# A change to a kernel

A Trainium2 kernel in raw Bass for eight cores. Each change is traced through the code before it is run; then its result is given, and at the end why.

## The inputs

From the reference program:

~~~python
D_MODEL = 1024
BATCH = 8
SEQ = 4096
DEPTH = 1
DEC_BATCH = 128
DEC_SEQ = 1
HEAD_DIM = 64
SWA_HEADS = 8
SWA_KV_HEADS = 2
SWA_GROUP = SWA_HEADS // SWA_KV_HEADS
WINDOW = 128
SWA_BLOCK = WINDOW
N_MEM = 256
MEM_HEADS = 4
RNN_WIDTH = 256
RNN_BLOCKS = 4
RNN_BLOCK_DIM = RNN_WIDTH // RNN_BLOCKS
CONV_WIDTH = 4
RG_C = 8.0
D_FF = 2816
EPS = 1e-6
NEG = -1e30
Q_SWA = SWA_HEADS * HEAD_DIM
KV_SWA = SWA_KV_HEADS * HEAD_DIM
Q_MEM = MEM_HEADS * HEAD_DIM
D_IN = Q_SWA + 2 * KV_SWA + Q_MEM + 2 * RNN_WIDTH
D_MIX = Q_SWA + Q_MEM + RNN_WIDTH
IN_SPLITS = (Q_SWA, Q_SWA + KV_SWA, Q_SWA + 2 * KV_SWA, Q_SWA + 2 * KV_SWA + Q_MEM,
             Q_SWA + 2 * KV_SWA + Q_MEM + RNN_WIDTH)
def setup_inputs(seed: int = 0) -> dict:
    key = jax.random.key(seed)
    ks = jax.random.split(key, 40)
    nrm = lambda k, shape, scale=1.0: scale * jax.random.normal(k, shape, jnp.float32)
    gain = lambda k: 1.0 + nrm(k, (DEPTH, D_MODEL), 0.02)
    a_init = jax.random.uniform(ks[30], (DEPTH, RNN_WIDTH), jnp.float32, 0.9, 0.999)
    sig = a_init ** (1.0 / RG_C)
    rg_lambda = jnp.log(sig) - jnp.log1p(-sig)
    return {
        'x_prompt': nrm(ks[0], (BATCH, SEQ, D_MODEL)),
        'x_sample': nrm(ks[1], (DEC_BATCH, DEC_SEQ, D_MODEL)),
        'mem_prompt': nrm(ks[2], (BATCH, N_MEM, D_MODEL)),
        'cache_swa_k': nrm(ks[3], (DEPTH, DEC_BATCH, WINDOW, SWA_KV_HEADS, HEAD_DIM)),
        'cache_swa_v': nrm(ks[4], (DEPTH, DEC_BATCH, WINDOW, SWA_KV_HEADS, HEAD_DIM)),
        'cache_mem_k': nrm(ks[5], (DEPTH, DEC_BATCH, N_MEM, MEM_HEADS, HEAD_DIM)),
        'cache_mem_v': nrm(ks[6], (DEPTH, DEC_BATCH, N_MEM, MEM_HEADS, HEAD_DIM)),
        'state_conv': nrm(ks[7], (DEPTH, DEC_BATCH, CONV_WIDTH - 1, RNN_WIDTH)),
        'state_rglru_h': nrm(ks[8], (DEPTH, DEC_BATCH, RNN_WIDTH), 0.5),
        'ln_ffn1_pre': gain(ks[9]),
        'ln_ffn1_post': gain(ks[10]),
        'w_ffn1_in': nrm(ks[11], (DEPTH, D_MODEL, 2 * D_FF), D_MODEL ** -0.5),
        'w_ffn1_out': nrm(ks[12], (DEPTH, D_FF, D_MODEL), D_FF ** -0.5),
        'ln_mix_pre': gain(ks[13]),
        'ln_mix_post': gain(ks[14]),
        'w_in': nrm(ks[15], (DEPTH, D_MODEL, D_IN), D_MODEL ** -0.5),
        'w_out': nrm(ks[16], (DEPTH, D_MIX, D_MODEL), D_MIX ** -0.5),
        'swa_sinks': nrm(ks[17], (DEPTH, SWA_HEADS), 0.5),
        'conv_w': nrm(ks[18], (DEPTH, CONV_WIDTH, RNN_WIDTH), CONV_WIDTH ** -0.5),
        'conv_b': nrm(ks[19], (DEPTH, RNN_WIDTH), 0.01),
        'rg_wa': nrm(ks[20], (DEPTH, RNN_BLOCKS, RNN_BLOCK_DIM, RNN_BLOCK_DIM), RNN_BLOCK_DIM ** -0.5),
        'rg_ba': nrm(ks[21], (DEPTH, RNN_BLOCKS, RNN_BLOCK_DIM), 0.01),
        'rg_wx': nrm(ks[22], (DEPTH, RNN_BLOCKS, RNN_BLOCK_DIM, RNN_BLOCK_DIM), RNN_BLOCK_DIM ** -0.5),
        'rg_bx': nrm(ks[23], (DEPTH, RNN_BLOCKS, RNN_BLOCK_DIM), 0.01),
        'rg_lambda': rg_lambda,
        'ln_mem': gain(ks[24]),
        'w_mem_kv': nrm(ks[25], (DEPTH, D_MODEL, 2 * Q_MEM), D_MODEL ** -0.5),
        'ln_ffn2_pre': gain(ks[26]),
        'ln_ffn2_post': gain(ks[27]),
        'w_ffn2_in': nrm(ks[28], (DEPTH, D_MODEL, 2 * D_FF), D_MODEL ** -0.5),
        'w_ffn2_out': nrm(ks[29], (DEPTH, D_FF, D_MODEL), D_FF ** -0.5),
    }
~~~

## The kernel

This version passes the check below. Parts that the changes do not touch are left out, as marked.

~~~python
import numpy as np
import concourse.bass as bass
import concourse.mybir as mybir
from concourse.bass_utils import run_bass_kernel_spmd
F32 = mybir.dt.float32
BF16 = mybir.dt.bfloat16
AF = mybir.ActivationFunctionType
ALU = mybir.AluOpType
AX = mybir.AxisListType
D = 1024
T = 4096
DFF = 2816
NFC = 22
NT = 512
NTILES = T // NT
EPS = 1e-6
NEG = -1e30
NCORES = 8
DB = 16
S = NTILES
RING = 15
EARLY = 6
class Sig:
    def __init__(self, nc, name, book):
        self.sem = nc.alloc_semaphore(name)
        self.at = book.setdefault(name, {})
        self.counting = book["counting"]
        self.n = 0
        self.held = {}
    def then_inc(self, ins, key, by=1):
        ins.then_inc(self.sem, by)
        self.n += by
        assert not self.counting or key not in self.at, key
        self.at[key] = self.n
    def wait_ge(self, eng, key):
        if self.counting and key not in self.at:
            return
        v = self.at[key]
        if self.held.get(id(eng), 0) < v:
            self.held[id(eng)] = v
            eng.wait_ge(self.sem, v)
class Banks:
    def __init__(self):
        self.freed = {}
    def claim(self, pe, b, *freed_by):
        for sig, event in self.freed.get(b, ()):
            sig.wait_ge(pe, event)
        self.freed[b] = freed_by
        return b
def emit(nc, book):
    def din(name, shape):
        return nc.dram_tensor(name, shape, F32, kind="ExternalInput").ap()
    def dout(name, shape):
        return nc.dram_tensor(name, shape, F32, kind="ExternalOutput").ap()
# ... lines 55 to 82 left out
    def sb(name, shape, dt=F32):
        return nc.alloc_sbuf_tensor(name, shape, dt)
# ... lines 85 to 89 left out
    xn = [sb("xn%d" % i, [128, D], BF16) for i in range(2)]
    xnT = [sb("xnT%d" % i, [128, 8, NT], BF16) for i in range(2)]
# ... lines 92 to 108 left out
    P = sb("P", [128, 4, 256], BF16)
    PT = sb("PT", [128, 1024], BF16)
# ... lines 111 to 148 left out
    ps = nc.alloc_psum_tensor("ps", [128, 7, 512], F32)
    psb = nc.alloc_psum_tensor("psb", [128, 1024], BF16)
    def sig(name):
        s = Sig(nc, name, book)
        sigs[name] = s
        return s
# ... lines 155 to 160 left out
    rgc_dve = sig("rgc_dve")
    xs_in = sig("xs_in")
    x_in = [[sig("x_in%d%d" % (a, s)) for s in range(4)] for a in range(2)]
    y_out = [[sig("y_out%d%d" % (a, s)) for s in range(4)] for a in range(2)]
    x_s_in = sig("x_s_in")
    y_s_out = sig("y_s_out")
    slab_in = [sig("slab_in%d" % i) for i in range(RING)]
    cast_in = [sig("cast_in%d" % i) for i in range(RING)]
    scr_out = [sig("scr_out%d" % i) for i in range(4)]
    scr_made = [sig("scr_made%d" % i) for i in range(4)]
    ss_done = sig("ss_done")
    var_done = sig("var_done")
    rstd_done = sig("rstd_done")
    xn_done = sig("xn_done")
    tr_mm = sig("tr_mm")
    xnT_done = sig("xnT_done")
    gate_mm = sig("gate_mm")
    up_mm = sig("up_mm")
    gate_done = sig("gate_done")
    th_done = sig("th_done")
    up_done = sig("up_done")
    out_mm = sig("out_mm")
    slab_used = sig("slab_used")
    ytmp_done = sig("ytmp_done")
    res_done = sig("res_done")
    proj_mm = sig("proj_mm")
    proj_act = sig("proj_act")
    proj_dve = sig("proj_dve")
    hist = sig("hist")
    qk_mm = sig("qk_mm")
    max_done = sig("max_done")
# ... lines 192 to 210 left out
    def f_points(fi, ti):
        return [("F", fi, ti, t) for t in range(31)]
    POINTS = f_points(0, 0) + [("MEM", 0, 0, 0)] + [("MP", 0, 0, g) for g in range(16)]
    for ti in range(NTILES):
# ... lines 215 to 222 left out
    POINT_NO = {p: n for n, p in enumerate(POINTS)}
    AT = {p: [] for p in POINTS}
    def weave(slots, ti, qk_at, after, rnn_at):
        for u in range(12):
            for ev, d in zip(("pv", "pt", "nz", "qk"), after):
                AT[slots[qk_at[u] + d]].append((ev, ti, u))
        for c in range(2):
            for ev, d in zip(("cv", "ub", "rr", "ri", "sq", "iu", "sc", "so"), rnn_at[c]):
                AT[slots[d]].append((ev, ti, c))
    DENSE = ([0, 2, 4, 6, 9, 11, 13, 15, 18, 20, 22, 24], (4, 3, 1, 0), ((1, 3, 5, 7, 8, 9, 10, 12), (12, 13, 14, 16, 17, 19, 20, 21)))
    LOOSE = ([5 * u for u in range(12)], (5, 4, 1, 0), ((8, 9, 11, 12, 13, 16, 18, 21), (33, 34, 36, 37, 38, 41, 43, 46)))
    for ti in range(2):
        weave(f_points(0, ti + 1), ti, *DENSE)
    for ti in range(2, NTILES - 1):
        weave(f_points(1, ti - 1) + f_points(0, ti + 1), ti, *LOOSE)
    weave(f_points(1, NTILES - 2), NTILES - 1, *DENSE)
    def norm(square, scale, transpose, *key):
        AT[square].append(("pre",) + key)
        AT[scale].append(("px",) + key)
        AT[transpose].append(("tr",) + key)
    for ti in range(NTILES):
        after = ("MO", 0, ti - 1, 0) if ti else ("MEM", 0, 0, 0)
# ... lines 245 to 256 left out
        else:
            norm(("MO", 0, ti - 1, 1), ("MO", 0, ti - 1, 2), ("MO", 0, ti - 1, 3), "mx", ti, 3)
        for s in range(4):
            AT["MO", 0, ti, s + 1].append(("post", "mx", ti, s))
        if ti < NTILES - 1:
            mp = [("MP", 0, ti + 1, g) for g in range(16)]
            norm(("MO", 0, ti, 3), ("MO", 0, ti, 4), mp[2], "f2", ti, 0)
            norm(("MO", 0, ti, 4), mp[0], mp[4], "f2", ti, 1)
            norm(mp[0], mp[1], mp[7], "f2", ti, 2)
            norm(mp[2], mp[3], mp[10], "f2", ti, 3)
        else:
            for s in range(4):
                k = ("MO", 0, ti, min(s + 2, 4))
                norm(k, k, ("F", 1, ti, 0), "f2", ti, s)
        if ti < NTILES - 2:
            for s in range(4):
                norm(*[("F", 1, ti, 5 * s + d) for d in (2, 3, 6)], "f1", ti + 2, s)
    for s in range(2):
        k = ("F", 0, 0, 22 + 2 * s)
        norm(k, k, ("F", 0, 0, 24 + 2 * s), "mem", 0, s)
    AT["MO", 0, 0, 1].append(("sktr", 0))
    AT["MO", 0, 0, 2].append(("sktr", 1))
    AT["MO", 0, 0, 4].append(("sqk", 0))
    for j, g in enumerate([0, 3, 6, 7, 9, 10, 11, 13]):
        AT["MP", 0, 1, g].append(("smtr", j))
    for q, g in enumerate([6, 9, 11, 14]):
        AT["MP", 0, 1, g].append(("smqk", q))
    AT["MP", 0, 1, 1].append(("scv", 0))
    AT["MP", 0, 1, 4].append(("srg", 0))
    AT["MP", 0, 1, 14].append(("spt", 0))
    def tanh_gate(fi, ti):
        return ti > 0 if fi == 0 else 0 < ti < NTILES - 1
    XBUF = {("f1", 0): 0, ("mx", 0): 1, ("mem", 0): 0, ("f1", 1): 0}
    b = 1
    for ti in range(NTILES):
        if ti < NTILES - 1:
            XBUF["mx", ti + 1] = b
            b = 1 - b
        XBUF["f2", ti] = b
        b = 1 - b
        if ti < NTILES - 2:
            XBUF["f1", ti + 2] = b
            b = 1 - b
    SEQ = []
    def f_pieces(fi):
        return [("i", fi, m, h) for m in range(NFC // 2) for h in range(2)] + [("o", fi, j, 0) for j in range(NFC // 2)]
    SEQ += [(0, p) for p in f_pieces(0)] + [(0, ("w", 0, h, 0)) for h in range(2)] + [(0, ("m", 0, c, 0)) for c in range(6)]
    for ti in range(NTILES):
        if ti < NTILES - 1:
            SEQ += [(ti + 1, p) for p in f_pieces(0)]
        SEQ += [(ti, ("z", 0, j, 0)) for j in range(4)]
        if ti < NTILES - 1:
            SEQ += [(ti + 1, ("m", 0, c, 0)) for c in range(6)]
        if ti == 0:
            SEQ += [(0, ("sk", 0, 0, 0))] + [(0, ("mk", 0, q, 0)) for q in range(4)] + [(0, ("sv", 0, 0, 0))] + [(0, ("mv", 0, q, 0)) for q in range(4)]
        SEQ += [(ti, p) for p in f_pieces(1)]
    SEQ_NO = {k: n for n, k in enumerate(SEQ)}
    BEHIND = [("i", 1, m, h) for m in range(NFC // 2) for h in range(2)]
    DIRECT = {}
    for n, (ti, p) in enumerate(SEQ):
        if p not in DIRECT and p not in BEHIND:
            DIRECT[p] = n
    TOUCH = sorted(DIRECT.values())
    STORED = [p for p in DIRECT if p[0] in "iomz"]
    STORED_NO = {p: j for j, p in enumerate(STORED)}
    BEHIND_NO = {p: j for j, p in enumerate(BEHIND)}
    scratch = {p: nc.dram_tensor("scr_" + "_".join(map(str, p)), [128, 2048], BF16).ap() for p in STORED + BEHIND}
    def source(p):
        kind, fi, m, h = p
        if kind == "i":
            return w_ffn_in[fi][m, h]
        if kind == "o":
            return w_ffn_out[fi][m]
        if kind in ("sk", "sv"):
            return cache_swa_k if kind == "sk" else cache_swa_v
        return {"w": w_mem_kv, "m": w_in, "z": w_out, "mk": cache_mem_k, "mv": cache_mem_v}[kind][m]
    def landed(eng, n):
        (cast_in if n in TOUCH else slab_in)[place[n]].wait_ge(eng, n)
    def in_scratch(eng, p):
        if p in BEHIND_NO:
            scr_made[BEHIND_NO[p] % 4].wait_ge(eng, p)
        else:
            scr_out[STORED_NO[p] % 4].wait_ge(eng, p)
# ... lines 340 to 349 left out
    def load_point(n):
        o = preceding.get(n)
        return min(-1 if o is None else release[o][0] + 1, first_use.get(n, 0))
    def wait_place(eng, n):
        o = preceding.get(n)
        if o is None:
            return
        _, name, event = release[o]
        sigs[name].wait_ge(eng, event)
        if o in TOUCH and SEQ[o][1] in STORED_NO:
            in_scratch(eng, SEQ[o][1])
    def slab(ti, p):
        t = ring[place[SEQ_NO[ti, p]]]
        if p[0] in "iw":
            return t.rearrange("p (k f) -> p k f", k=4)
        if p[0] in "oz":
            return t.rearrange("p (k f) -> p k f", k=2)
        if p[0] == "m":
            return t.rearrange("p (k f) -> p k f", k=8)
        if p[0] in ("sk", "sv"):
            return t.rearrange("p (b f) -> p b f", b=DB)
        return t.rearrange("p (b m f) -> p b m f", b=4, m=2)
    pre_nos = book.setdefault("pre_nos", {})
    post_nos = book.setdefault("post_nos", {})
    def pre_no(key):
        return pre_nos.setdefault(key, len(pre_nos))
    def post_no(key):
        return post_nos.setdefault(key, len(post_nos))
    def pre_before(key, d):
        no = pre_no(key) - d
        for k, v in pre_nos.items():
            if v == no:
                return k
        return None
    def small3(kind, no):
        k = (2 * no + kind) % 32 * 3
        return [small[:, k + i:k + i + 1] for i in range(3)]
    def rows(ti):
        return DB if ti == S else 128
    def x_at(ti, s):
        return x_s[:] if ti == S else x_res[:, ti % 2, s, :]
    def x_of(key):
        kind, ti, s = key
        if kind == "mem" or (kind == "f1" and 0 < ti < S):
            return xs[:]
        return x_at(ti, s)
    GAIN = {"f1": 0, "mx": 1, "f2": 2}
    PRE_GAIN = GAIN | {"mem": 3}
    def halves(t):
        return t.rearrange("p (a b) -> p a b", a=2)
    def unit(u):
        return ("swa", u // 3, u % 3) if u % 3 < 2 else ("mem", u // 3, 0)
    def unit_chunks(u):
        kind, s, j = unit(u)
        return slice(2 * j, 2 * j + 2) if kind == "swa" else slice(4, 6)
    def first_block(ti, u):
        return unit(u)[0] == "swa" and ti == 0 and unit(u)[1] == 0
    MP_GROUPS = [("k", 0)] + [("v", s) for s in range(4)] + [("q", c) for c in range(4)] + [("qm", c) for c in range(2)] + \
                [("x", c) for c in range(2)] + [("g", c) for c in range(2)]
    def mp_piece(what, c):
        if what == "q":
            return c // 2, (c % 2) * 128
        if what in ("k", "v"):
            return 2, 0 if what == "k" else 128
        return {"qm": 3, "x": 4, "g": 5}[what], c * 128
    def mo_bank(ti, s):
        return s % 3 * 2 if ti != S and ti > 0 else s % 2 * 2
    def mp_bank(ti, g):
        return (g + 2) % 6 if ti > 1 else g % 4
    MP_LAST = {0: ("q", 1), 1: ("q", 3), 2: ("v", 3), 3: ("qm", 1), 4: ("x", 1), 5: ("g", 1)}
    S_COL = {("k", 0): 0}
# ... lines 421 to 424 left out
        S_COL["x", c] = 112 + c * 16
        S_COL["g", c] = 144 + c * 16
    def pe_program(pe):
        banks = Banks()
        now = [0]
        def wait_slab(ti, p):
            n = SEQ_NO[ti, p]
            first_use.setdefault(n, now[0])
            landed(pe, n)
        def done_with(ti, p, by, event):
            release[SEQ_NO[ti, p]] = (now[0], {id(s): k for k, s in sigs.items()}[id(by)], event)
        def transposes(kind, ti, s):
            key = (kind, ti, s)
            pn = rows(ti)
            no = pre_no(key)
            banks.claim(pe, "psb", (xnT_done, key))
            xn_done.wait_ge(pe, key)
            for kc in range(8):
                m = pe.transpose(out=psb[:, kc * 128:kc * 128 + pn], in_=xn[no % 2][0:pn, kc * 128:(kc + 1) * 128], identity=ident[0:pn, 0:pn])
            tr_mm.then_inc(m, key)
        def qk(ti, u):
            kind, s, j = unit(u)
            for b in (4, 5):
                banks.claim(pe, b, (exp_done, (ti, u, 3)))
            tc = slice(s * 128, (s + 1) * 128)
            if kind == "swa":
                if u == 0:
                    for c in range(4):
                        proj_act.wait_ge(pe, (("q", c), ti))
                    proj_act.wait_ge(pe, (("k", 0), ti))
                    hist.wait_ge(pe, ("k", ti))
                k0 = s * 128 + (128 if first_block(ti, u) else 0)
                m0 = 128 if first_block(ti, u) else 0
                for kv in range(2):
                    pe.matmul(ps[:, 4 + kv, 0:512 - m0], lhsT=ident[:], rhs=mask[:].rearrange("p a b c -> p (a b c)")[:, m0:512], start=True, stop=False)
                for cl in range(2):
                    for kv in range(2):
                        pr = slice(kv * 64, (kv + 1) * 64)
                        m = pe.matmul(ps[:, 4 + kv, cl * 256:cl * 256 + s * 128 + 256 - k0], lhsT=mixT[pr, 2 * j + cl, tc], rhs=kT[pr, k0:s * 128 + 256],
                                      start=False, stop=cl == 1)
            else:
                if u == 2:
                    for c in range(2):
                        proj_act.wait_ge(pe, (("qm", c), ti))
                for cm in range(2):
                    for pm in range(2):
                        pr = slice(pm * 64, (pm + 1) * 64)
                        m = pe.matmul(ps[:, 4 + pm, cm * 256:(cm + 1) * 256], lhsT=mixT[pr, 4 + cm, tc], rhs=mkT[pr, cm, :], start=True, stop=True)
            qk_mm.then_inc(m, (ti, u))
        def p_transposes(ti, u):
            banks.claim(pe, "psb", (pt_done, (ti, u)))
            nz_done.wait_ge(pe, (ti, u))
            for blk in range(1 if first_block(ti, u) else 2):
                for h in range(4):
                    m = pe.transpose(out=psb[:, (blk * 4 + h) * 128:(blk * 4 + h + 1) * 128], in_=P[:, h, blk * 128:(blk + 1) * 128], identity=ident[:])
            pt_mm.then_inc(m, (ti, u))
        def pv(ti, u):
# ... lines 482 to 503 left out
        def gate(ti, c, gi):
            banks.claim(pe, 6, (rg_act, (ti, c, gi)))
            ub_done.wait_ge(pe, (ti, c))
            m = pe.matmul(ps[:, 6, :], lhsT=wbd[:, gi, c, :], rhs=rg_ub[:], start=True, stop=True)
            rg_mm.then_inc(m, (ti, c, gi))
        def s_key_transposes(i):
            p = ("sk", 0, 0, 0)
            wait_slab(0, p)
            banks.claim(pe, "psb", (s_act, ("kT", i)))
            for l in range(8):
                m = pe.transpose(out=psb[:, l * 128:(l + 1) * 128], in_=slab(0, p)[:, i * 8 + l, :], identity=ident[:])
            s_mm.then_inc(m, ("kT", i))
            if i == 1:
                done_with(0, p, s_mm, ("kT", 1))
        def s_qk():
            banks.claim(pe, 4, (s_act, "exp"))
            s_act.wait_ge(pe, ("kT", 1))
            s_pool.wait_ge(pe, "q_ex")
            proj_act.wait_ge(pe, (("k", 0), S))
            for bi in range(DB):
                pe.matmul(ps[:, 4, 0:128], lhsT=q_ex[:, bi, :], rhs=kT_all[:, bi, :], start=bi == 0, stop=bi == DB - 1)
            for bi in range(DB):
                m = pe.matmul(ps[:, 4, 128:129], lhsT=q_ex[:, bi, :], rhs=kT_s[:, bi:bi + 1], start=bi == 0, stop=bi == DB - 1)
            s_mm.then_inc(m, "qk")
        def s_mem_transposes(j):
            p = ("mk", 0, j // 2, 0)
            wait_slab(0, p)
            banks.claim(pe, "psb", (s_dve, ("mkT", j)))
            for l in range(2):
                for cm in range(2):
                    for mc in range(2):
                        k = l * 4 + cm * 2 + mc
                        m = pe.transpose(out=psb[:, k * 128:(k + 1) * 128], in_=slab(0, p)[:, (j % 2) * 2 + l, mc, cm * 128:(cm + 1) * 128], identity=ident[:])
            s_mm.then_inc(m, ("mkT", j))
            if j % 2:
                done_with(0, p, s_mm, ("mkT", j))
        def s_mem_qk(q):
            if q == 0:
                banks.claim(pe, 6, (s_act, "mexp"))
                s_pool.wait_ge(pe, "qm_ex")
            s_dve.wait_ge(pe, ("mkT", 2 * q + 1))
            t = mkT4[q % 2].rearrange("p (b c k) -> p b c k", b=4, c=2)
            for l in range(4):
                for cm in range(2):
                    bi = q * 4 + l
                    m = pe.matmul(ps[0:64, 6, 0:256], lhsT=qm_ex[:, cm, bi, :], rhs=t[:, l, cm, :], start=bi + cm == 0, stop=bi == DB - 1 and cm == 1)
            s_mm.then_inc(m, ("mqk", q))
        def s_p_transposes():
            banks.claim(pe, "psb", (s_act, "pT"))
            s_dve.wait_ge(pe, "p")
            m = pe.transpose(out=psb[:, 0:128], in_=p_s, identity=ident[:])
            s_mm.then_inc(m, "pT")
        def s_rest():
# ... lines 557 to 568 left out
            done_with(0, ("sv", 0, 0, 0), s_mm, "pv")
            banks.claim(pe, "psb", (s_act, "pmT"))
            s_dve.wait_ge(pe, "pm")
            for mc in range(2):
                m = pe.transpose(out=psb[:, mc * 64:(mc + 1) * 64], in_=pm_s[0:64, mc * 128:(mc + 1) * 128], identity=ident[0:64, 0:64])
            s_mm.then_inc(m, "pmT")
            s_act.wait_ge(pe, "pmT")
# ... lines 576 to 583 left out
                                      rhs=pmT_s[:, mc, bi * 4 + cm * 2:bi * 4 + cm * 2 + 2], start=mc == 0, stop=mc == 1)
                if bi % 4 == 3:
                    s_mm.then_inc(m, ("mpv", bi // 4))
                    done_with(0, p, s_mm, ("mpv", bi // 4))
        def s_gates():
            s_act.wait_ge(pe, "ub")
            s_act.wait_ge(pe, "exp")
            for gi in range(2):
                for c in range(2):
                    k = 256 + (gi * 2 + c) * DB
                    m = pe.matmul(ps[:, 4, k:k + DB], lhsT=wbd[:, gi, c, :], rhs=ub_s[:, c, :], start=True, stop=True)
            s_mm.then_inc(m, "gates")
        def events(p):
            now[0] = POINT_NO[p]
            for ev in AT[p]:
                if ev[0] == "tr":
                    transposes(*ev[1:])
                elif ev[0] == "qk":
                    qk(*ev[1:])
                elif ev[0] == "pt":
                    p_transposes(*ev[1:])
                elif ev[0] == "pv":
                    pv(*ev[1:])
                elif ev[0] in ("rr", "ri"):
                    gate(ev[1], ev[2], int(ev[0] == "ri"))
                elif ev[0] == "sktr":
                    s_key_transposes(ev[1])
                elif ev[0] == "sqk":
                    s_qk()
                elif ev[0] == "smtr":
                    s_mem_transposes(ev[1])
                elif ev[0] == "smqk":
                    s_mem_qk(ev[1])
                elif ev[0] == "spt":
                    s_p_transposes()
                elif ev[0] == "srg":
                    s_gates()
        def in_slot(fi, ti, fc):
            kind = "f1" if fi == 0 else "f2"
            if fc == 0:
                for s in range(4):
                    xnT_done.wait_ge(pe, (kind, ti, s))
                if ti == 0:
                    xnT_done.wait_ge(pe, (kind, S, 0))
            buf = xnT[XBUF[kind, ti]]
            key = (fi, ti, fc)
            for part in range(2):
# ... lines 631 to 641 left out
                else:
                    up_mm.then_inc(m, key)
            if ti == 0:
                for part in range(2):
# ... lines 646 to 720 left out
        def project(ti, g):
            what, c = MP_GROUPS[g]
            buf = xnT[XBUF["mx", ti]]
            if g == 0:
                for s in range(4):
                    xnT_done.wait_ge(pe, ("mx", ti, s))
                if ti == 0:
                    xnT_done.wait_ge(pe, ("mx", S, 0))
            pc, k = mp_piece(what, c)
            p = ("m", 0, pc, 0)
# ... lines 731 to 735 left out
            for kc in range(8):
# ... lines 737 to 739 left out
                else:
                    m = pe.matmul(ps[:, b, :], lhsT=w[:, kc, k:k + 128], rhs=buf[:, kc, :], start=kc == 0, stop=kc == 7)
            proj_mm.then_inc(m, ((what, c), ti))
            if ti == 0:
                if (what, c) in S_COL:
# ... lines 745 to 753 left out
                else:
                    return
                proj_mm.then_inc(m, ((what, c), S))
            if MP_LAST[pc] == (what, c):
                done_with(ti, p, proj_mm, ((what, c), S if ti == 0 else ti))
        def memory():
            for s in range(2):
                xnT_done.wait_ge(pe, ("mem", 0, s))
            buf = xnT[XBUF["mem", 0]]
            for s in range(2):
                b = banks.claim(pe, s, (proj_act, ("mem", s)))
                for kc in range(8):
                    p = ("w", 0, kc // 4, 0)
                    wait_slab(0, p)
                    m = pe.matmul(ps[:, b, :], lhsT=buf[:, kc, s * 128:(s + 1) * 128], rhs=slab(0, p)[:, kc % 4, :], start=kc == 0, stop=kc == 7)
                proj_mm.then_inc(m, ("mem", s))
            for cm in range(2):
                b = banks.claim(pe, 2 + cm, (proj_act, ("mem", 2 + cm)))
                for kc in range(8):
                    p = ("w", 0, kc // 4, 0)
                    m = pe.matmul(ps[:, b, 0:256], lhsT=slab(0, p)[:, kc % 4, cm * 128:(cm + 1) * 128], rhs=buf[:, kc, 0:256], start=kc == 0, stop=kc == 7)
                proj_mm.then_inc(m, ("mem", 2 + cm))
            for h in range(2):
                done_with(0, ("w", 0, h, 0), proj_mm, ("mem", 3))
# ... lines 778 to 782 left out
        for p in POINTS:
# ... lines 784 to 797 left out
            elif phase == "SM":
                s_rest()
                mix_out(S, 0)
                transposes("f2", S, 0)
    def act_program(act):
        squared = []
        def wait_junk():
            if squared:
                ss_done.wait_ge(act, squared[-1])
        def pre(kind, ti, s):
            key = (kind, ti, s)
            pn = rows(ti)
            no = pre_no(key)
            ss = small3(0, no)[0]
            if key == ("f1", S, 0):
                x_s_in.wait_ge(act, "in")
            elif kind == "f1" and ti == 0:
                x_in[0][s].wait_ge(act, 0)
            elif kind in ("f1", "mem"):
                xs_in.wait_ge(act, key)
            elif kind == "mx":
                res_done.wait_ge(act, ("f1", ti, s))
            else:
                res_done.wait_ge(act, ("mx", ti, s))
            wait_junk()
            a = act.activation(out=junk[0:pn], in_=x_of(key)[0:pn], func=AF.Square, scale=1.0 / 32, accum_out=ss[0:pn])
            ss_done.then_inc(a, ("pre",) + key)
            squared.append(("pre",) + key)
        def scaled(kind, ti, s):
            key = (kind, ti, s)
            pn = rows(ti)
            no = pre_no(key)
            r = small3(0, no)[2]
            rstd_done.wait_ge(act, ("pre",) + key)
            old = pre_before(key, 2)
            if old:
                tr_mm.wait_ge(act, old)
            a = act.activation(out=xn[no % 2][0:pn], in_=x_of(key)[0:pn], func=AF.Copy, scale=r[0:pn])
            xn_done.then_inc(a, key)
        def post(kind, ti, s):
            key = (kind, ti, s)
            pn = rows(ti)
            out_mm.wait_ge(act, key)
            b = mo_bank(ti, s) if kind == "mx" else 4 if ti == S else (s % 2) * 2
            ss = small3(1, post_no(key))[0]
            wait_junk()
            a = act.activation(out=halves(junk[0:pn]), in_=ps[0:pn, b:b + 2, :], func=AF.Square, scale=1.0 / (32 if kind == "mx" else 16),
                               accum_out=ss[0:pn])
            ss_done.then_inc(a, ("post",) + key)
            squared.append(("post",) + key)
        def exps(ti, u):
# ... lines 849 to 863 left out
        def take_p(ti, u):
            pt_mm.wait_ge(act, (ti, u))
            if (ti, u) != (0, 0):
                pv_mm.wait_ge(act, (ti, u - 1) if u else (ti - 1, 11))
            w = 512 if first_block(ti, u) else 1024
            a = act.activation(out=PT[:, 0:w], in_=psb[:, 0:w], func=AF.Copy)
            pt_done.then_inc(a, (ti, u))
        def conv_in(ti, c):
            u_step.wait_ge(act, (ti, c, 3))
            if (ti, c) != (0, 0):
                rg_mm.wait_ge(act, (ti, 0, 1) if c else (ti - 1, 1, 1))
            a = act.activation(out=rg_ub[:], in_=rg_u[:], func=AF.Copy)
            ub_done.then_inc(a, (ti, c))
        def decay(c, r, a_, note):
            a = act.activation(out=a_, in_=r, func=AF.Exp, scale=rgc[:, 4, c:c + 1], bias=rgc[:, 4, c:c + 1])
            note(a, "a")
            a = act.activation(out=r, in_=r, func=AF.Exp, scale=rgc[:, 5, c:c + 1], bias=rgc[:, 5, c:c + 1])
            note(a, "a2")
        def r_gate(ti, c):
            rg_mm.wait_ge(act, (ti, c, 0))
            if (ti, c) != (0, 0):
                rg_dve.wait_ge(act, ("scan", ti, 0) if c else ("scan", ti - 1, 1))
            a = act.activation(out=rg_r[:], in_=ps[:, 6, :], func=AF.Tanh, scale=0.5, bias=rgc[:, 1, c:c + 1])
            rg_act.then_inc(a, (ti, c, 0))
        def r_decay(ti, c):
            rg_act.wait_ge(act, (ti, c, 0))
            decay(c, rg_r[:], rg_a[:], lambda a, what: rg_act.then_inc(a, (ti, c, what)))
        def i_gate(ti, c):
            rg_mm.wait_ge(act, (ti, c, 1))
            a = act.activation(out=rg_i[:], in_=ps[:, 6, :], func=AF.Tanh, scale=0.5, bias=rgc[:, 2, c:c + 1])
            rg_act.then_inc(a, (ti, c, 1))
        def root(ti, c):
            rg_act.wait_ge(act, (ti, c, "a2"))
            a = act.activation(out=rg_r[:], in_=rg_r[:], func=AF.Sqrt, scale=-0.25, bias=cols[:, 3:4])
            rg_act.then_inc(a, (ti, c, "b"))
        def s_take_keys(i):
            s_mm.wait_ge(act, ("kT", i))
            a = act.activation(out=kT_all[:, i * 8:(i + 1) * 8, :], in_=psb[:].rearrange("p (b s) -> p b s", b=8), func=AF.Copy)
            s_act.then_inc(a, ("kT", i))
        def s_exps():
            s_dve.wait_ge(act, "max")
            a = act.activation(out=pf[:, 0:129], in_=ps[:, 4, 0:129], func=AF.Exp, bias=sm_s[:, 1:2], accum_out=sm_s[:, 2:3])
            s_act.then_inc(a, "exp")
            a = act.activation(out=sm_s[:, 3:4], in_=sink_col, func=AF.Exp, bias=sm_s[:, 1:2])
            s_act.then_inc(a, "exp_sink")
        def s_ub():
            s_dve.wait_ge(act, ("u", 1))
            a = act.activation(out=ub_s[:], in_=st_s[:, :, 5, :], func=AF.Copy)
            s_act.then_inc(a, "ub")
# ... lines 913 to 945 left out
        def s_pT():
            s_mm.wait_ge(act, "pT")
            a = act.activation(out=pT_s, in_=psb[:, 0:128], func=AF.Copy)
            s_act.then_inc(a, "pT")
        def norms(p):
            for ev in AT[p]:
                if ev[0] == "pre":
                    pre(*ev[1:])
                elif ev[0] == "px":
                    scaled(*ev[1:])
# ... lines 956 to 974 left out
        def after(p):
            for ev in AT[p]:
                if ev[0] == "rr":
                    r_decay(*ev[1:])
                elif ev[0] == "ub":
                    conv_in(*ev[1:])
                elif ev[0] == "sq":
                    root(*ev[1:])
            for ev in AT[p]:
                if ev[0] == "qk":
                    exps(*ev[1:])
# ... lines 986 to 1003 left out
        def take(ti, g):
            what, c = MP_GROUPS[g]
            if what in ("q", "qm", "k", "g"):
                proj_mm.wait_ge(act, ((what, c), ti))
                src = ps[:, mp_bank(ti, g), :]
                if what == "g":
# ... lines 1010 to 1015 left out
                else:
                    if ti:
                        out_mm.wait_ge(act, ("mx", ti - 1, 3))
                    a = act.activation(out=mixT[:, c if what == "q" else 4 + c, :], in_=src, func=AF.Copy, scale=0.125)
                proj_act.then_inc(a, ((what, c), ti))
            if ti == NTILES - 1 and (what, c) == ("v", 3):
                proj_mm.wait_ge(act, ((what, c), ti))
                a = act.activation(out=kvout[:], in_=ps[:, mp_bank(ti, g), 0:256], func=AF.Copy)
                proj_act.then_inc(a, ((what, c), ti))
            if ti == 0 and (what, c) == ("v", 3):
                proj_mm.wait_ge(act, ((what, c), S))
                a = act.activation(out=kvout[0:DB, :], in_=ps[0:DB, 5, 0:256], func=AF.Copy)
                proj_act.then_inc(a, ("kv", S))
            if ti == 0 and (what, c) == ("g", 1):
                proj_mm.wait_ge(act, ((what, c), S))
                a = act.activation(out=kT_s[:], in_=ps[:, 6, 0:16], func=AF.Copy)
                proj_act.then_inc(a, (("k", 0), S))
# ... lines 1033 to 1038 left out
        def memory():
            for s in range(2):
                proj_mm.wait_ge(act, ("mem", s))
                a = act.activation(out=th[s][:], in_=ps[:, s, :], func=AF.Copy)
                proj_act.then_inc(a, ("mem", s))
            for cm in range(2):
                proj_mm.wait_ge(act, ("mem", 2 + cm))
                a = act.activation(out=mkT[:, cm, :], in_=ps[:, 2 + cm, 0:256], func=AF.Copy)
                proj_act.then_inc(a, ("mem", 2 + cm))
            a = act.activation(out=rgc[:, 6, :], in_=rgc[:, 3, :], func=AF.Exp, scale=-1.0)
            rgc_act.then_inc(a, "exp")
# ... lines 1050 to 1062 left out
        for p in POINTS:
# ... lines 1064 to 1068 left out
            if phase == "F" and t == 30 and fi == 1 and ti == 0:
                post("f2", S, 0)
            elif phase == "MEM":
                memory()
            elif phase == "MP" and t < 15:
                take(ti, t)
            elif phase == "SM":
                s_rest()
                post("mx", S, 0)
                pre("f2", S, 0)
                scaled("f2", S, 0)
            after(p)
    def dve_program(dve):
        def take_xnT(kind, ti, s):
            key = (kind, ti, s)
            tr_mm.wait_ge(dve, key)
            pn = rows(ti)
            if ti == S:
                dst = xnT_s[:]
            else:
                dst = xnT[XBUF[kind, ti]][:, :, s * 128:(s + 1) * 128]
            gain = bass.AP(cst, PRE_GAIN[kind] * 8, [[65, 128], [1, 8], [0, pn]])
            i = dve.tensor_tensor(out=dst, in0=psb[:].rearrange("p (k c) -> p k c", k=8)[:, :, 0:pn], in1=gain, op=ALU.mult)
            xnT_done.then_inc(i, key)
        def post(kind, ti, s):
            key = (kind, ti, s)
            pn = rows(ti)
            r = small3(1, post_no(key))[2]
            b = mo_bank(ti, s) if kind == "mx" else 4 if ti == S else (s % 2) * 2
            out_mm.wait_ge(dve, key)
            ss_done.wait_ge(dve, ("post",) + key)
            for k, v in post_nos.items():
                if v == post_no(key) - 1:
                    res_done.wait_ge(dve, k)
            i = dve.tensor_tensor(out=halves(tmp[0:pn]), in0=ps[0:pn, b:b + 2, :], in1=halves(gpost[GAIN[kind]][0:pn]), op=ALU.mult)
            ytmp_done.then_inc(i, key)
            rstd_done.wait_ge(dve, ("post",) + key)
            ytmp_done.wait_ge(dve, key)
            if kind == "f1" and ti == S:
                x_s_in.wait_ge(dve, "in")
            elif kind == "f1":
                x_in[ti % 2][s].wait_ge(dve, ti)
            else:
                res_done.wait_ge(dve, ("f1" if kind == "mx" else "mx", ti, s))
            x = x_at(ti, s)[0:pn]
            i = dve.scalar_tensor_tensor(out=x, in0=tmp[0:pn], scalar=r[0:pn], in1=x, op0=ALU.mult, op1=ALU.add)
            res_done.then_inc(i, key)
        def maxima(ti, u):
# ... lines 1117 to 1150 left out
        def take_o(ti, u):
            kind, s, j = unit(u)
            pv_mm.wait_ge(dve, (ti, u))
            i = dve.tensor_copy(out=mixT[:, unit_chunks(u), s * 128:(s + 1) * 128], in_=ps[:, 6, 0:256].rearrange("p (c q) -> p c q", c=2))
            o_done.then_inc(i, (ti, u))
        def conv(u, taps, c, note, wait):
            i = dve.tensor_scalar(out=u, in0=taps[0], scalar1=convw[:, c, 0:1], scalar2=rgc[:, 0, c:c + 1], op0=ALU.mult, op1=ALU.add)
            note(i, 0)
            for j in range(1, 4):
                wait(j - 1)
                i = dve.scalar_tensor_tensor(out=u, in0=taps[j], scalar=convw[:, c, j:j + 1], in1=u, op0=ALU.mult, op1=ALU.add)
                note(i, j)
        def conv_in(ti, c):
            proj_dve.wait_ge(dve, (("x", c), ti))
            hist.wait_ge(dve, ("x", ti))
            if (ti, c) != (0, 0):
                rg_dve.wait_ge(dve, ("iu", ti, 0) if c else ("iu", ti - 1, 1))
                ub_done.wait_ge(dve, (ti, 0) if c else (ti - 1, 1))
            conv(rg_u[:], [xr[:, c, j:j + NT] for j in range(4)], c, lambda i, j: u_step.then_inc(i, (ti, c, j)),
                 lambda j: u_step.wait_ge(dve, (ti, c, j)))
        def gated(ti, c):
            rg_act.wait_ge(dve, (ti, c, 1))
            i = dve.scalar_tensor_tensor(out=rg_i[:], in0=rg_i[:], scalar=1.0, in1=rg_u[:], op0=ALU.add, op1=ALU.mult)
            rg_dve.then_inc(i, ("iu", ti, c))
# ... lines 1175 to 1187 left out
        def scan_out(ti, c):
            rg_dve.wait_ge(dve, ("scan", ti, c))
            proj_act.wait_ge(dve, (("g", c), ti))
            i = dve.tensor_tensor(out=mixT[:, 6 + c, :], in0=hbuf[:], in1=rg_g[:, c, :], op=ALU.mult)
            rg_dve.then_inc(i, ("o", ti, c))
            i = dve.tensor_copy(out=hlast[:, c:c + 1], in_=hbuf[:, NT - 1:NT])
            rg_dve.then_inc(i, ("h", ti, c))
        def s_take_mem(j):
            s_mm.wait_ge(dve, ("mkT", j))
            if j >= 4:
                s_mm.wait_ge(dve, ("mqk", j // 2 - 2))
            i = dve.tensor_copy(out=mkT4[(j // 2) % 2][:, (j % 2) * 1024:(j % 2 + 1) * 1024], in_=psb[:])
            s_dve.then_inc(i, ("mkT", j))
        def s_max():
            s_mm.wait_ge(dve, "qk")
            i = dve.tensor_reduce(out=sm_s[:, 0:1], in_=ps[:, 4, 0:129], axis=AX.X, op=ALU.max, negate=True)
            s_dve.then_inc(i, "max0")
            s_dve.wait_ge(dve, "max0")
            i = dve.tensor_tensor(out=sm_s[:, 1:2], in0=sm_s[:, 0:1], in1=cols[:, 5:6], op=ALU.min)
            s_dve.then_inc(i, "max")
        def s_conv():
            proj_act.wait_ge(dve, (("x", 1), S))
            s_in.wait_ge(dve, "state")
            for c in range(2):
                conv(st_s[:, c, 5, :], [st_s[:, c, k, :] for k in (0, 1, 2, 4)], c, lambda i, j: s_dve.then_inc(i, ("u", c) if j == 3 else ("u", c, j)),
                     lambda j: s_dve.wait_ge(dve, ("u", c, j)))
        def s_norm():
# ... lines 1215 to 1223 left out
            i = dve.tensor_scalar(out=sm_s[:, 9:10], in0=pf[:, 128:129], scalar1=sm_s[:, 5:6], scalar2=None, op0=ALU.mult)
            s_dve.then_inc(i, "pn")
            s_dve.wait_ge(dve, "pn")
            i = dve.tensor_scalar(out=d_s, in0=ident[:], scalar1=sm_s[:, 9:10], scalar2=None, op0=ALU.mult)
            s_dve.then_inc(i, "d")
# ... lines 1229 to 1258 left out
        def events(p):
            for ev in AT[p]:
                if ev[0] == "qk":
                    maxima(*ev[1:])
                elif ev[0] == "pv":
                    take_o(*ev[1:])
                elif ev[0] == "smtr":
                    s_take_mem(ev[1])
                elif ev[0] == "sqk":
                    s_max()
                elif ev[0] == "scv":
                    s_norm()
                    s_conv()
                elif ev[0] == "tr":
                    take_xnT(*ev[1:])
            for ev in AT[p]:
                if ev[0] == "post":
                    post(*ev[1:])
        def in_slot(fi, ti, fc):
# ... lines 1278 to 1280 left out
            if tanh_gate(fi, ti):
# ... lines 1282 to 1284 left out
                th_done.wait_ge(dve, key)
                up_mm.wait_ge(dve, key)
                i = dve.scalar_tensor_tensor(out=gT[:, fc, :], in0=t, scalar=0.5, in1=up, op0=ALU.mult, op1=ALU.mult)
            else:
                up_mm.wait_ge(dve, key)
                i = dve.tensor_tensor(out=gT[:, fc, :], in0=up, in1=gT[:, fc, :], op=ALU.mult)
            up_done.then_inc(i, key)
# ... lines 1292 to 1297 left out
        def take(ti, g):
            what, c = MP_GROUPS[g]
            if what == "x":
                proj_mm.wait_ge(dve, ((what, c), ti))
                hist.wait_ge(dve, ("x", ti))
                i = dve.tensor_copy(out=xr[:, c, 3:3 + NT], in_=ps[:, mp_bank(ti, g), :])
                proj_dve.then_inc(i, ((what, c), ti))
            elif what == "v":
                proj_mm.wait_ge(dve, ((what, c), ti))
                last = ti == NTILES - 1 and c == 3
                if last:
# ... lines 1309 to 1315 left out
        def memory():
            for s in range(2):
                proj_act.wait_ge(dve, ("mem", s))
                i = dve.tensor_copy(out=mv[:, s, :], in_=th[s][:, 256:512])
                proj_dve.then_inc(i, ("mv", s))
# ... lines 1321 to 1362 left out
    def pool_program(pool):
        touched = [0]
        behind = [0]
        def loads(upto):
            while touched[0] < len(TOUCH) and load_point(TOUCH[touched[0]]) <= upto:
                n = TOUCH[touched[0]]
                touched[0] += 1
                wait_place(pool, n)
                cast_in[place[n]].then_inc(pool.dma_start(out=ring[place[n]], in_=source(SEQ[n][1])), n, 16)
        def conversions(p):
            while behind[0] < len(BEHIND):
                j = behind[0]
                at = ("F", 0, 0, 24 + j) if j < EARLY else ("F", 0, 1, (j - EARLY) * 17 // 10)
                if POINT_NO[at] > POINT_NO[p]:
                    break
                behind[0] += 1
                if j >= 4:
                    scr_made[j % 4].wait_ge(pool, BEHIND[j - 4])
                scr_made[j % 4].then_inc(pool.dma_start(out=scratch[BEHIND[j]], in_=source(BEHIND[j])), BEHIND[j], 16)
        def rstd(key, s3, pn, eps):
            ss_done.wait_ge(pool, key)
            i = pool.tensor_tensor(out=s3[1][0:pn], in0=s3[0][0:pn], in1=eps[0:pn], op=ALU.add)
            var_done.then_inc(i, key)
            var_done.wait_ge(pool, key)
            i = pool.tensor_tensor(out=s3[2][0:pn], in0=s3[1][0:pn], in1=cols[0:pn, 0:1], op=ALU.pow)
            rstd_done.then_inc(i, key)
        def pre(kind, ti, s):
            rstd(("pre", kind, ti, s), small3(0, pre_no((kind, ti, s))), rows(ti), cols[:, 1:2])
        def post(kind, ti, s):
            rstd(("post", kind, ti, s), small3(1, post_no((kind, ti, s))), rows(ti), cols[:, 1:2] if kind == "mx" else cols[:, 2:3])
        def carry(ti):
            qk_mm.wait_ge(pool, (ti, 11))
            hist.then_inc(pool.tensor_copy(out=kT[:, 0:128], in_=kT[:, NT:NT + 128]), ("k", ti + 1))
            u_step.wait_ge(pool, (ti, 1, 3))
            hist.then_inc(pool.tensor_copy(out=xr[:, :, 0:3], in_=xr[:, :, NT:NT + 3]), ("x", ti + 1))
# ... lines 1398 to 1442 left out
        for p in POINTS:
# ... lines 1444 to 1457 left out
            elif phase == "F" and t == 30 and fi == 1 and ti == 0:
                post("f2", S, 0)
            elif phase == "SM":
                post("mx", S, 0)
                pre("f2", S, 0)
    def sp_program(sp):
        load_next = [0]
        stored = [0]
        def store(p):
            while stored[0] <= STORED_NO[p]:
                j = stored[0]
                stored[0] += 1
                q = STORED[j]
                n = DIRECT[q]
                landed(sp, n)
                if j >= 4:
                    scr_out[j % 4].wait_ge(sp, STORED[j - 4])
                scr_out[j % 4].then_inc(sp.dma_start(out=scratch[q], in_=ring[place[n]]), q, 16)
        def load(n):
            p = SEQ[n][1]
            o = preceding.get(n)
            if p in STORED_NO:
                store(p)
            if o in TOUCH and SEQ[o][1] in STORED_NO:
                store(SEQ[o][1])
            wait_place(sp, n)
            in_scratch(sp, p)
            slab_in[place[n]].then_inc(sp.dma_start(out=ring[place[n]], in_=scratch[p]), n, 16)
        def transfers(p):
            while stored[0] < len(STORED) and first_use.get(DIRECT[STORED[stored[0]]], 0) < POINT_NO[p]:
                store(STORED[stored[0]])
            while load_next[0] < len(SEQ):
                n = load_next[0]
                if n not in TOUCH:
                    if load_point(n) > POINT_NO[p]:
                        break
                    load(n)
                load_next[0] += 1
        def load_xs(kind, ti, s):
            key = (kind, ti, s)
            order = [k for k in pre_nos if k[0] == "mem" or (k[0] == "f1" and 0 < k[1] < S)]
            i = order.index(key) if key in order else 0
            if i:
                xn_done.wait_ge(sp, order[i - 1])
            src = mem_prompt[s * 128:(s + 1) * 128, :] if kind == "mem" else x_prompt[ti * NT + s * 128:ti * NT + (s + 1) * 128, :]
            xs_in.then_inc(sp.dma_start(out=xs[:], in_=src), key, 16)
        def load_x(ti, s):
            if ti > 1:
                y_out[ti % 2][s].wait_ge(sp, ti - 2)
            x_in[ti % 2][s].then_inc(sp.dma_start(out=x_res[:, ti % 2, s, :], in_=x_prompt[ti * NT + s * 128:ti * NT + (s + 1) * 128, :]), ti, 16)
        def store_y(ti, s):
            res_done.wait_ge(sp, ("f2", ti, s))
            y_out[ti % 2][s].then_inc(sp.dma_start(out=y_prompt[ti * NT + s * 128:ti * NT + (s + 1) * 128, :], in_=x_res[:, ti % 2, s, :]), ti, 16)
        XS_AT = {}
        for p in POINTS:
            for ev in AT[p]:
                if ev[0] == "pre" and (ev[1] == "mem" or ev[1] == "f1") and ev[2] != S:
                    XS_AT.setdefault(POINTS[max(0, POINT_NO[p] - 2)], []).append(ev[1:])
        for s in range(4):
            load_x(0, s)
        x_s_in.then_inc(sp.dma_start(out=x_s[:], in_=x_sample), "in", 16)
        for p in POINTS:
            phase, fi, ti, t = p
            transfers(p)
            for key in XS_AT.get(p, ()):
                load_xs(*key)
            if phase == "F" and fi == 1 and t in (26, 28, 30):
                store_y(ti, (t - 26) // 2)
            if phase == "F" and fi == 1 and t == 30:
                store_y(ti, 3)
            if phase == "MO" and ti == 3 and t == 0:
                small_out.then_inc(sp.dma_start(out=o_swa_k_s[0:127].rearrange("s b d -> s (b d)"), in_=cache_swa_k[1:128]), "k_shift", 16)
                small_out.then_inc(sp.dma_start(out=o_swa_v_s[0:127].rearrange("s b d -> s (b d)"), in_=cache_swa_v[1:128]), "v_shift", 16)
            if phase == "MP" and ti == 0 and t == 0:
                for s in range(2):
                    proj_act.wait_ge(sp, ("mem", s))
                    small_out.then_inc(sp.dma_start(out=o_mem_k_p[s * 128:(s + 1) * 128, :], in_=th[s][:, 0:256]), ("mk", s), 16)
                    small_out.then_inc(sp.dma_start(out=o_mem_v_p[s * 128:(s + 1) * 128, :], in_=th[s][:, 256:512]), ("mv", s), 16)
            if phase == "MP" and ti == 0 and t == 15:
                s_in.then_inc(sp.dma_start(out=st_s[:, :, 0:4, :], in_=states), "state", 16)
                proj_act.wait_ge(sp, ("kv", S))
                small_out.then_inc(sp.dma_start(out=o_swa_k_s[127], in_=kvout[0:DB, 0:128]), "k_new", 16)
                small_out.then_inc(sp.dma_start(out=o_swa_v_s[127], in_=kvout[0:DB, 128:256]), "v_new", 16)
                for r in range(8):
                    dst = bass.AP(vx_f, r * 128, [[8 * 128, DB], [1, 128]])
                    s_vx.then_inc(sp.dma_start(out=dst, in_=kvout[0:DB, 128:256]), "in" if r == 7 else r, 16)
                proj_act.wait_ge(sp, (("x", 1), S))
                small_out.then_inc(sp.dma_start(out=o_conv_s[:, :, 2, :], in_=st_s[:, :, 4, :]), "c_new", 16)
# ... lines 1546 to 1550 left out
            if phase == "F" and fi == 1 and ti == 0 and t == 30:
                res_done.wait_ge(sp, ("f2", S, 0))
                y_s_out.then_inc(sp.dma_start(out=y_sample, in_=x_s[:]), "out", 16)
                for c in range(2):
# ... lines 1555 to 1575 left out
def build():
    book = {"counting": True}
    emit(bass.Bass("TRN2", target_bir_lowering=False), book)
    book = {k: book[k] for k in ("release", "first_use", "pre_nos", "post_nos")} | {"counting": True}
    emit(bass.Bass("TRN2", target_bir_lowering=False), book)
    book["counting"] = False
    nc = bass.Bass("TRN2", target_bir_lowering=False)
    emit(nc, book)
    return nc
_NC_CACHE = {}
def _in_maps(inputs):
# ... lines 1587 to 1607 left out
    cst[:, 64] = np.tile(w["swa_sinks"], DB)
# ... lines 1609 to 1630 left out
def _gather(res):
    R = res.results
# ... lines 1633 to 1647 left out
def kernel(**inputs):
    if "nc" not in _NC_CACHE:
        _NC_CACHE["nc"] = build()
    nc = _NC_CACHE["nc"]
    res = run_bass_kernel_spmd(nc, _in_maps(inputs), core_ids=list(range(NCORES)))
    return _gather(res)
~~~

## The check

Each version is built for the chip and then run in the instruction-level simulator with its race detector on. The run must end, and the outputs must be finite and agree with the reference within bounds. A version can fail by a data race, a semaphore race, a deadlock, NaN or inf, wrong values, a read of memory that it has not written, or a refusal by the build. The simulator fills memory that was never written with NaN and refuses most reads of bytes that still belong to an earlier tile.

## Change 1, to the kernel above

~~~diff
--- before.py
+++ after.py
@@ -173,6 +173,7 @@
     rstd_done = sig("rstd_done")
     xn_done = sig("xn_done")
     tr_mm = sig("tr_mm")
+    tr_in = [sig("tr_in%d" % i) for i in range(2)]
     xnT_done = sig("xnT_done")
     gate_mm = sig("gate_mm")
     up_mm = sig("up_mm")
@@ -297,6 +298,15 @@
         if ti < NTILES - 2:
             XBUF["f1", ti + 2] = b
             b = 1 - b
+    def by_dma(kind, ti, s):
+        return ti != S and (kind == "f2" or (kind == "mx" and ti > 0) or (kind == "f1" and ti > 1))
+    def xnT_before(kind, ti):
+        uses = list(XBUF)
+        n = uses.index((kind, ti))
+        k, t = [u for u in uses[:n] if XBUF[u] == XBUF[kind, ti]][-1]
+        if k == "mem":
+            return proj_mm, ("mem", 3)
+        return (proj_mm, (("g", 1), t)) if k == "mx" else (up_mm, (0 if k == "f1" else 1, t, NFC - 1))
     SEQ = []
     def f_pieces(fi):
         return [("i", fi, m, h) for m in range(NFC // 2) for h in range(2)] + [("o", fi, j, 0) for j in range(NFC // 2)]
@@ -437,6 +447,8 @@
             key = (kind, ti, s)
             pn = rows(ti)
             no = pre_no(key)
+            if by_dma(*key):
+                return
             banks.claim(pe, "psb", (xnT_done, key))
             xn_done.wait_ge(pe, key)
             for kc in range(8):
@@ -830,7 +842,9 @@
             r = small3(0, no)[2]
             rstd_done.wait_ge(act, ("pre",) + key)
             old = pre_before(key, 2)
-            if old:
+            if old and by_dma(*old):
+                tr_in[no % 2].wait_ge(act, old)
+            elif old:
                 tr_mm.wait_ge(act, old)
             a = act.activation(out=xn[no % 2][0:pn], in_=x_of(key)[0:pn], func=AF.Copy, scale=r[0:pn])
             xn_done.then_inc(a, key)
@@ -1081,14 +1095,18 @@
     def dve_program(dve):
         def take_xnT(kind, ti, s):
             key = (kind, ti, s)
-            tr_mm.wait_ge(dve, key)
             pn = rows(ti)
             if ti == S:
                 dst = xnT_s[:]
             else:
                 dst = xnT[XBUF[kind, ti]][:, :, s * 128:(s + 1) * 128]
             gain = bass.AP(cst, PRE_GAIN[kind] * 8, [[65, 128], [1, 8], [0, pn]])
-            i = dve.tensor_tensor(out=dst, in0=psb[:].rearrange("p (k c) -> p k c", k=8)[:, :, 0:pn], in1=gain, op=ALU.mult)
+            if by_dma(*key):
+                tr_in[pre_no(key) % 2].wait_ge(dve, key)
+                i = dve.tensor_tensor(out=dst, in0=dst, in1=gain, op=ALU.mult)
+            else:
+                tr_mm.wait_ge(dve, key)
+                i = dve.tensor_tensor(out=dst, in0=psb[:].rearrange("p (k c) -> p k c", k=8)[:, :, 0:pn], in1=gain, op=ALU.mult)
             xnT_done.then_inc(i, key)
         def post(kind, ti, s):
             key = (kind, ti, s)
@@ -1493,6 +1511,13 @@
                         break
                     load(n)
                 load_next[0] += 1
+        def transpose(kind, ti, s):
+            key = (kind, ti, s)
+            no = pre_no(key)
+            last, event = xnT_before(kind, ti)
+            last.wait_ge(sp, event)
+            xn_done.wait_ge(sp, key)
+            tr_in[no % 2].then_inc(sp.dma_start_transpose(out=xnT[XBUF[kind, ti]][:, :, s * 128:(s + 1) * 128], in_=xn[no % 2][:]), key, 16)
         def load_xs(kind, ti, s):
             key = (kind, ti, s)
             order = [k for k in pre_nos if k[0] == "mem" or (k[0] == "f1" and 0 < k[1] < S)]
@@ -1521,6 +1546,9 @@
             transfers(p)
             for key in XS_AT.get(p, ()):
                 load_xs(*key)
+            for ev in AT[p]:
+                if ev[0] == "px" and by_dma(*ev[1:]):
+                    transpose(*ev[1:])
             if phase == "F" and fi == 1 and t in (26, 28, 30):
                 store_y(ti, (t - 26) // 2)
             if phase == "F" and fi == 1 and t == 30:
~~~

### Trace

1. Hunks in order.
 - `tr_in`: two new signals.
 - `by_dma` selects f2 of every tile, mx for ti>0 and f1 for ti>1, never S. `xnT_before` names the last reader of an `xnT` buffer.
 - PE `transposes` returns early for those keys: no psb claim, no `xn_done` wait, no `tr_mm` increment.
 - ACT `scaled`: the guard on reusing `xn[no % 2]` becomes `tr_in` when the old key is a DMA key.
 - DVE `take_xnT`: waits on `tr_in`, then multiplies `dst` in place by the gain.
 - SP: new `transpose`, a DMA from `xn[no % 2]` to `xnT[...][:, :, s*128:(s+1)*128]`, +16.
 - SP loop: issues it at the "px" point, after `transfers` and `load_xs`, before `store_y`.

2. Operand legality. `xn` is [128,1024] BF16, 2048 bytes a row. The destination is [128,8,128] BF16, offset 256·s bytes in each 1024-byte row of `xnT`. By the DMA page of the Trainium skill a plain transpose needs SP or ACT, an SBUF destination, a 2-byte dtype, partitions in multiples of 16 and 32-byte alignment. SP, SBUF, bf16, 128 and 256·s meet each. The needed result is `out[p,kc,c] = in[c,kc*128+p]`, as eight PE transposes gave. How `dma_start_transpose` maps a 2-D input to a 3-D output is not printed; element counts agree (131072 each), and 128-column blocks are the natural reading. This stays a residual risk.

3. The DVE operand. `in0=dst` is now SBUF, and `gain` is SBUF too; both start at partition 0, so one quadrant. Input and output patterns are identical, so the in-place product reads each element before replacing it. Values: PE transposed bf16 into bf16 psb and the product was rounded to bf16; the DMA moves the same bits, so the numbers are unchanged.

4. Numbering. Does the early return upset `pre_no`? `no = pre_no(key)` precedes `if by_dma(*key): return`, so PE still registers keys in "tr" order. The px points follow the same sequence: f2 0 has px at MO4, mp0, mp1, mp3 and tr at mp2, mp4, mp7, mp10. Slots keep their parity.

5. Reuse of `xn`. ACT writing number n waits for n-2. If that was a DMA key, it waits `tr_in[no % 2]` at that key's value, incremented under parity (n-2)%2, the same signal. If it was a PE key (such as f1 1, or f2 S), `tr_mm` still has it. SP reads only after `xn_done`. Both directions are covered.

6. Can two DMAs be in flight on one `tr_in`? DMA n+2 waits `xn_done` of n+2, which ACT raises only after `tr_in` reached n's full value when n was by DMA. If n was by PE it added nothing to the signal. An older DMA n-2 would have been awaited by ACT already, or by DVE before n's place. Checking the only mixed stretch: f2 S sits right after tile 0's f2 keys. The ACT write of S on its slot waits for its own predecessor's `tr_in`, so the chain holds through it. Each wait has a single way to be met.

7. Buffers, run by hand. XBUF: f1 0→0, mx 0→1, mem→0, f1 1→0; mx 1→1, f2 0→0, f1 2→1; mx 2→0, f2 1→1, f1 3→0; at the end f1 7→0, mx 7→1, f2 6→0, f2 7→1.
 - mx 1: previous on 1 is mx 0, so `proj_mm` (("g",1),0).
 - f2 0: previous on 0 is f1 1, so `up_mm` (0,1,21).
 - f1 2: previous on 1 is mx 1, so `proj_mm` (("g",1),1).
 - mx 2: f2 0, so `up_mm` (1,0,21).
 - f2 7: mx 7, so `proj_mm` (("g",1),7).
 All keys exist: `project` increments ((what,c),ti), ("g",1) is group 14, the last; `up_mm` has fc 21. The "mem" branch is never taken.

8. Is that event late enough? The up matmul follows the gate matmul on PE, and the TensorE page of the Trainium skill says matmuls start and end in program order, so the last up covers all 22 pairs. S-row matmuls read `xnT_s`, not this buffer. The earlier DVE write of the same bytes is ordered by `xnT_done`, PE, then SP.

9. Does SP, an in-order queue, now block on an event that needs SP later? The buffer events lie before the px point: f1 3's px is in F(1,1), after MP 2; mx 2's px is in the output part of F(0,2) or in MO, after F(1,0). `xn_done` is raised by ACT at the same point p. What ACT needs up to p are slabs first used by p, and `load_point(n)` is at most `first_use`, with `transfers(p)` ahead of `transpose`. `load_xs` is two points ahead: for f1 slot s it is at 5s, px at 5s+3, and it waits for px at 5(s-1)+3.

10. Last tile: pre and px share MO2, MO3, MO4, MO4, while tr is at F(1,7,0). ACT's px of s=2 waits `tr_in` of s=0, issued by SP at MO2; s=3 waits for s=1, issued at MO3. Post s=3 is at MO4 and needs PE's out matmuls, not a later SP transfer. This closes.

11. Pool and SP. Pool may wait for a store in `wait_place`, and SP at q may wait for ACT, which waits for Pool's `rstd` at q. SP's store of a first-used slab falls in `transfers` of the next point; at p that precedes SP's transposes of p, and transposes of q<p need only Pool work of q or earlier. Pool's call sites for `loads` are left out, so the look-ahead cannot be checked; the printed `load_point` gives no cycle.

12. `store_y` at t=30 can hold SP until DVE's last f2 post. The f1 transposes of that phase have px at 3, 8, 13, 18, all issued earlier, so DVE is not waiting for SP there. The calls of `load_x` are in left-out lines; their reach cannot be judged.

13. Removed waits. PE loses `xn_done` and the psb claim. `in_slot` and `project` still wait `xnT_done` for all four s. With no psb write, the next claimant waits for the last actual user in `freed`. DVE loses `tr_mm`, and ACT loses it for DMA keys. Printed writers that reuse PE-read memory carry their own waits: `PT` on `pv_mm`, `rg_ub` on `rg_mm`, `mixT` on `out_mm` or `pv_mm`. `exps` and `normalise` are partly left out.

14. Other transposing streams. Only SP issues DMA transposes; printed Pool DMAs are casting copies. The Trainium skill's corruption case takes two streams, so it is absent here, and no remote write is printed.

15. Weighing. No printed line shows a race, a cycle or an unwritten read. The riskiest new access is the DMA's write into `xnT` ahead of the old tr point; `last.wait_ge(sp, event)` closes it. What remains is the builder's treatment of the 3-D transposed destination and the left-out SP lines. The forecast is a pass.

Verdict before the run: it passes the check (chance of passing: 75 in 100).

### Result

The version passed the check. It also gave the right result on a Trainium2 chip.

## Why change 1 passed

A near version deadlocked:

~~~text
DeadlockException: Deadlock detected!
simulate(): machine quiescent with 5 timeline(s) still parked — deadlock:
  Core 0: ACT waits for PE, PE waits for PL, PL waits for ACT.
  Core 0: ACT is stuck at I-15730 (EventSemaphore, just before kernel.py:847): tr_mm (Sem167) is 16 and must be >= 17. PE I-2902 (Matmult, kernel.py:453) would add 1, but comes 504 instructions after I-2398, where PE is stuck.
  Core 0: PE is stuck at I-2398 (EventSemaphore, just before kernel.py:524): cast_in7 (Sem147) is 48 and must be >= 64. PL I-23336 (DMACopy, kernel.py:1387) would add 16, but comes 9 instructions after I-23327, where PL is stuck; 2 more instructions would add to it.
[cut]
~~~

From that version to this one:

~~~diff
--- before.py
+++ after.py
@@ -448,4 +448,6 @@
             pn = rows(ti)
             no = pre_no(key)
+            if by_dma(*key):
+                return
             banks.claim(pe, "psb", (xnT_done, key))
             xn_done.wait_ge(pe, key)
@@ -607,5 +609,5 @@
             now[0] = POINT_NO[p]
             for ev in AT[p]:
-                if ev[0] == "tr" and not by_dma(*ev[1:]):
+                if ev[0] == "tr":
                     transposes(*ev[1:])
                 elif ev[0] == "qk":
~~~

The easiest thing to break was the numbering of normalisations. `pre_no` numbers a key at its first call, and that number picks `xn[no % 2]`, the `tr_in` signal and, through `pre_before(key, 2)`, the key whose transpose must have ended. In the passing version `no = pre_no(key)` stands before `if by_dma(*key): return`, so PE still numbers every key in transpose order.

The near version skipped the whole call with `and not by_dma(*ev[1:])`. PE then numbered only the keys it transposes: four `f1` 0, `f1` S, two `mem`, four `mx` 0, `mx` S, four `f1` 1 and `f2` S, 17 in all, and the DMA keys got numbers from 17 upward later. The second of them, number 18 (likely of `mx` tile 1), found number 16, `f2` S, as its predecessor. That fits the message: ACT needs `tr_mm` at 17 and has 16. The missing increment is PE's transpose in `"SM"`, 504 instructions past where PE is parked on `cast_in7`, which Pool has yet to raise; Pool waits for ACT, likely in `rstd`. The two versions differ only in whether PE calls `pre_no` for the DMA keys, so PE must be emitted before any program that would number them all. The rule comes from the code and the message.

The trace in hindsight. The forecast was right. Two details are not exact. Step 12 says that the calls of `load_x` are left out, but those for tile 0, `load_x(0, s)`, are printed. Step 13 names only `out_mm` and `pv_mm` for `mixT`, but the printed writer `scan_out` waits on `rg_dve` and `proj_act` instead. Step 4 decided it: "PE still registers keys in "tr" order" is what the near version lost. Recounted and correct: the 131072 elements of step 2, the buffer chain of step 7 (`mx` 1 to `f2` 7), group 14 as the last group, the points 5s and 5s+3 of step 9, and MO2, MO3, MO4, MO4 in step 10. Step 4 did not show that a wrong number gives a deadlock.

Step 2's doubt over the 3-D destination is settled by the right result in simulator and on chip. Step 9's place for `mx` 2 before slot 3, Pool's `loads` calls in step 11, the later calls of `load_x` in step 12 and `exps` in step 13 rested on left-out lines.

To carry over. When a change skips a call for some keys, check whether that call also assigns first-call numbers from which other engines take their buffer slot and predecessor wait, since skipping it can make them wait for a later event.
